# Decoder layer: two feed-forwards, attention, RWKV mixing and memory cross-attention

A Trainium2 kernel in Tile, and a series of changes to it. Each change is traced through the code, then its result is given.

The kernel runs one decoder layer on 256 tokens: a feed-forward, a mixing stage with attention and an RWKV branch, a cross-attention to a memory, and a second feed-forward. Weights arrive by DMA in pairs of 128-row chunks, ScalarE and VectorE split them into a high and a low float32r part, and TensorE multiplies them in three passes into PSUM banks of the tags `acc` (4 slots) and `two` (2 slots). Small tasks such as transposes, norms and softmaxes are generators that `bg.tick()` advances between the matmuls of a product. In the mixing stage most activations live in tag `t4` with 20 slots, while shorter-lived work uses tag `mk` with 6. Tile derives waits from the reads and writes of tiles, and a tile gets its slot at its first write.

## The inputs

The reference program's inputs, by name, type and shape:

~~~text
x: float32 [1, 256, 2048]
mem: float32 [1, 256, 2048]
ffn1_norm: float32 [1, 2048]
ffn1_w_gate: float32 [1, 2048, 5632]
ffn1_w_up: float32 [1, 2048, 5632]
ffn1_w_down: float32 [1, 5632, 2048]
mix_norm: float32 [1, 2048]
w_in: float32 [1, 2048, 8992]
attn_sinks: float32 [1, 16]
rwkv_mu: float32 [1, 3360]
rwkv_w0: float32 [1, 1024]
rwkv_w2: float32 [1, 64, 1024]
rwkv_a0: float32 [1, 1024]
rwkv_a2: float32 [1, 64, 1024]
rwkv_g2: float32 [1, 160, 1024]
rwkv_k_k: float32 [1, 16, 64]
rwkv_k_a: float32 [1, 16, 64]
rwkv_r_k: float32 [1, 16, 64]
rwkv_ln_w: float32 [1, 1024]
rwkv_ln_b: float32 [1, 1024]
w_proj_attn: float32 [1, 1024, 2048]
w_proj_rwkv: float32 [1, 1024, 2048]
w_out: float32 [1, 2048, 2048]
cross_norm: float32 [1, 2048]
mem_norm: float32 [1, 2048]
w_cross_q: float32 [1, 2048, 512]
w_cross_kv: float32 [1, 2048, 1024]
w_cross_o: float32 [1, 512, 2048]
ffn2_norm: float32 [1, 2048]
ffn2_w_gate: float32 [1, 2048, 5632]
ffn2_w_up: float32 [1, 2048, 5632]
ffn2_w_down: float32 [1, 5632, 2048]
final_norm: float32 [2048]
~~~

## The kernel

This version passes the check below. Parts that the changes do not touch are left out, as marked.

~~~python
from contextlib import ExitStack, contextmanager, nullcontext
import concourse.bass as bass
import concourse.tile as tile
from concourse import mybir
from concourse._compat import with_exitstack
F32 = mybir.dt.float32
F32R = mybir.dt.float32r
AF = mybir.ActivationFunctionType
ALU = mybir.AluOpType
AX = mybir.AxisListType
PSUM = bass.MemoryType.PSUM
DRAM = bass.MemoryType.DRAM
P = 128
T = 256
D = 2048
DFF = 5632
KD = D // P
EPS = 1e-6
GN_EPS = 64e-5
NEG = -1e30
DECAY = 0.6065306597126334
ATTN_W, KV_W, RW = 1024, 256, 1024
C_RW = ATTN_W + 2 * KV_W
C_GATE = C_RW + 3360
KU = 2
UP, DOWN = 2.0**40, 2.0**-40
GROUPS = ((0, 4), (4, 4), (8, 3))
N4 = 20
NMK = 6
AHEAD, LOADED = 2, 4
RAW = 3
SEVEN = (0, 2, 4)
EARLY = tuple(q for q in range(max(SEVEN)) if q not in SEVEN)
SEVEN_DOWN = (2, 4)
def down_pairs(group):
    return (0,) if group == len(GROUPS) - 1 else (0, 2)
class Act:
    def __init__(self, hi, lo, per):
        self.parts, self.per, self.done = (hi, lo), per, set()
    def at(self, part, c, n=None):
        t, i = self.parts[part][c // self.per], c % self.per
        return t[:, i, :] if n is None else t[:, i : i + n, :]
class Interleave:
    def __init__(self):
        self.groups, self.seen = {}, set()
    def group(self, name, limit):
        self.groups[name] = (limit, [])
    def spawn(self, name, steps):
        self.groups[name][1].append(steps)
    def tick(self):
        for limit, queue in self.groups.values():
            for steps in queue[:limit]:
                if next(steps, self) is self:
                    queue.remove(steps)
    def until(self, met):
        for _ in range(10000):
            if met():
                return
            self.tick()
        raise RuntimeError("nothing brings it about")
    def drain(self):
        self.until(lambda: not any(q for _, q in self.groups.values()))
def feed_forward_plan(wg, wu, wd):
    for gi, (j0, nj) in enumerate(GROUPS):
        for j in range(j0, j0 + nj):
            if j == 0:
                for w in (wg, wu):
                    yield w, 0, KD, j * 512, 512
            else:
                yield (wg, wu), 0, KD, (j * 512, j * 512), SEVEN
        for n in (0, 2):
            if n in down_pairs(gi):
                yield (wd, wd), 4 * j0, 4 * nj, (n * 512, n * 512 + 512), SEVEN_DOWN
            else:
                for m in (n, n + 1):
                    yield wd, 4 * j0, 4 * nj, m * 512, 512
def weight_plan(a):
    w = {n: v[0] for n, v in a.items() if "_w_" in n or n.startswith("w_")}
    yield from feed_forward_plan(w["ffn1_w_gate"], w["ffn1_w_up"], w["ffn1_w_down"])
    yield None
    w_in = w["w_in"]
    cols = [ATTN_W, 0, 512]
    for c in cols:
        yield w_in, 0, KD, c, 512
    yield w_in, 0, KD, C_RW + 3 * RW, 288
# ... lines 86 to 102 left out
    for n in range(4):
        yield w["w_cross_o"], 0, 4, n * 512, 512
    yield None
    yield from feed_forward_plan(w["ffn2_w_gate"], w["ffn2_w_up"], w["ffn2_w_down"])
@with_exitstack
def decoder_layer(ctx: ExitStack, tc: tile.TileContext, a: dict, out: bass.AP):
    nc = tc.nc
    act, dve, pool, pe = nc.scalar, nc.vector, nc.gpsimd, nc.tensor
    cpool = ctx.enter_context(tc.tile_pool(name="const", bufs=1))
    xtp = ctx.enter_context(tc.tile_pool(name="xt", bufs=1))
    wp = ctx.enter_context(tc.tile_pool(name="w", bufs=3))
    stat = ctx.enter_context(tc.tile_pool(name="stat", bufs=3))
    ps = ctx.enter_context(tc.tile_pool(name="ps", bufs=3, space=PSUM))
    dram = ctx.enter_context(tc.tile_pool(name="dram", bufs=1, space=DRAM))
    bg = Interleave()
    bg.group("const", 1)
    bg.group("feat", 1)
    bg.group("attn", 2)
    bg.group("ew", 1)
    bg.group("inverse", 1)
    bg.group("chain", 3)
    bg.group("norm", 1)
    bg.group("mem", 1)
    def f32(x):
        return x.bitcast(F32)
    def acc():
        return ps.tile([P, 512], F32, tag="acc", name="acc", bufs=4)[:]
    def two():
        return ps.tile([P, 2, 512], F32, tag="two", name="two", bufs=2)
    def by_turns(products):
        prev = None
        for args in products:
            with tc.issue_after(prev.ins) if prev else nullcontext():
                prev = pe.matmul(*args, start=True, stop=True)
    def turn(blocks):
        prev = None
        for to, src in blocks:
            with tc.issue_after(prev.ins) if prev else nullcontext():
                prev = pe.transpose(to, src, ident[:])
    def wait_for(name):
        while name not in bg.seen:
            yield
    def idle(n):
        for _ in range(n):
            yield
    ones = cpool.tile([P, P], F32, name="ones")
    pool.memset(ones[:], 1.0)
    idle_bank = acc()
    for _ in range(11):
        pe.matmul(idle_bank[:, :P], ones[:], ones[:], start=True, stop=True)
    def select(out, in_, pattern, op, fill, base, mult):
        pool.affine_select(
            out=out, in_=in_, pattern=pattern, compare_op=op, fill=fill, base=base,
            channel_multiplier=mult,
        )
    ident = cpool.tile([P, P], F32, name="ident")
    select(ident[:], ones[:], [[-1, P]], ALU.is_equal, 0.0, 0, 1)
    abias = cpool.tile([P, 2, P], F32, name="abias")
    pool.memset(abias[:], 0.0)
    select(abias[:, 0, :], abias[:, 0, :], [[1, P]], ALU.is_gt, NEG, 0, -1)
    select(abias[:, 1, :], abias[:, 1, :], [[-1, P]], ALU.is_ge, NEG, 0, 1)
    ups = cpool.tile([P, P], F32, name="ups")
    pool.memset(ups[:], UP)
    mask3 = cpool.tile([P, 3, P], F32, name="mask3")
# ... lines 167 to 169 left out
    mask_l = cpool.tile([P, P], F32, name="mask_l")
    select(mask_l[:], ups[:], [[-1, P]], ALU.is_gt, 0.0, 0, 1)
    bdones = cpool.tile([P, P], F32, name="bdones")
    bdmean = cpool.tile([P, P], F32, name="bdmean")
    bdup = cpool.tile([P, P], F32, name="bdup")
# ... lines 175 to 182 left out
    center = cpool.tile([P, P], F32, name="center")
    dve.tensor_tensor(center[:], ident[:], bdmean[:], ALU.subtract)
    keep = cpool.tile([P, 2, P], F32, name="keep")
    pool.memset(keep[:], 1.0)
    pool.memset(keep[:, :, 0:1], 0.0)
    sinks = cpool.tile([P, 16], F32, name="sinks")
    pool.dma_start(sinks[:], a["attn_sinks"].broadcast_to([P, 16]))
    def vectors(name, n, queue):
        v = cpool.tile([P, n], F32, name=name)
        queue.dma_start(v[:], a[name])
        return v
# ... lines 194 to 199 left out
    nk_k = cpool.tile([P, 8], F32, name="nk_k")
    ok_a = cpool.tile([P, 8], F32, name="ok_a")
    def late_vectors():
        yield from idle(20)
        dve.tensor_scalar(nk_k[:], k_k, -1.0, None, ALU.mult)
        dve.tensor_scalar(ok_a[:], k_a, -1.0, 1.0, ALU.mult, ALU.add)
    gneps = cpool.tile([P, 1], F32, name="gneps")
    pool.memset(gneps[:], GN_EPS)
    nhalf = cpool.tile([P, 2], F32, name="nhalf")
    pool.memset(nhalf[:], -0.5)
    junk_t = cpool.tile([P, 512], mybir.dt.bfloat16, name="junk")
    plan, items, ends = [], [], []
    for entry in weight_plan(a):
        if entry is None:
            ends.append(len(items))
            continue
        plan.append(entry)
        w, k0, nk, c0, n = entry
        for q in range(nk // KU):
            items.append((w, k0 + KU * q, c0, n, isinstance(w, tuple) and q in n))
    raws, parts, newest = {}, {}, {}
    at = {"item": 0, "product": 0, "pool": None}
    def paired(i):
        return isinstance(items[i][0], tuple)
    def load(i, pieces=None):
# ... lines 225 to 227 left out
        if paired(i):
            raw = raws[i] = at["pool"].tile(
                [P, 2 * KU, 512], F32, tag="raw2", name="raw2", bufs=RAW
            )
            rows = slice(k * P, (k + KU) * P)
            for v, c, to in zip(w, c0, (raw[:, 0:4:3], raw[:, 1:3])):
                newest["load"] = nc.sync.dma_start(
                    to, v[rows, c : c + 512].rearrange("(a p) n -> p a n", p=P)
# ... lines 236 to 239 left out
        if wide:
            raw = at["pool"].tile([P, m * KU, n], F32, tag="raw2", name="raw2", bufs=RAW)
        else:
            raw = wp.tile([P, KU, n], F32, tag="raw", name="raw", bufs=4)
# ... lines 244 to 251 left out
    def split_raw(raw, pieces):
        n = raw.shape[2]
        hi = wp.tile([P, KU, n], F32R, tag="hi", name="hi")
        lo = wp.tile([P, KU, n], F32R, tag="lo", name="lo")
        for s, how in pieces:
            with how():
                newest["act"] = act.copy(hi[:, s], raw[:, s])
            newest["dve"] = dve.tensor_tensor(lo[:, s], raw[:, s], f32(hi[:, s]), ALU.subtract)
        return [(hi[:, j, :], lo[:, j, :]) for j in range(KU)]
    @contextmanager
    def behind_weights():
        with tc.issue_after(newest["act"].ins), tc.issue_after(newest["dve"].ins):
            yield
    WHOLE = ((slice(0, KU), nullcontext),)
    ONE = ((slice(0, 1), nullcontext),)
    EACH = tuple((slice(j, j + 1), nullcontext) for j in range(KU))
    def sums(raw):
        sp = at["pool"]
        ta, tb = (wp.tile([P, KU, 512], F32, tag="raw", name="raw", bufs=4) for _ in range(2))
        hi = sp.tile([P, 4, 512], F32R, tag="thi", name="thi")
        lo = sp.tile([P, 4, 512], F32R, tag="tlo", name="tlo")
# ... lines 273 to 295 left out
    def cost(i):
        return 2 if paired(i) else 1
# ... lines 298 to 314 left out
    def product(x: Act, w, skew=False, paired=False):
        pw, _, nk, _, n = plan[at["product"]]
        assert pw.tensor is w.tensor
        at["product"] += 1
        if paired:
            b = two()
            o = [b[:, t] for t in range(2)]
        else:
            o = [acc() for _ in range(2)]
        skewed = range(nk - AHEAD * KU - KU, nk, KU) if skew else range(nk, nk)
        for k in range(0, nk - KU * len(skewed), KU):
            bg.until(lambda: all(k + i in x.done for i in range(KU)))
            u = next_item()
            for t in range(2):
                multiply(o[t][:, :n], x, u, k, t, nk)
                bg.tick()
        last = [(k, next_item()) for k in skewed]
        for t in range(2):
            for k, u in last:
                multiply(o[t][:, :n], x, u, k, t, nk)
        return o
    def times(o, x, w, first, last, **how):
        (xh, xl), (hi, lo) = x, w
        pe.matmul(o, xh, hi, start=first, stop=False, **how)
        pe.matmul(o, xh, lo, start=False, stop=False, **how)
        pe.matmul(o, xl, hi, start=False, stop=last, **how)
    def multiply(o, x, u, k, t, nk):
        s = slice(t * P, (t + 1) * P)
        for i in range(KU):
            times(
                o, [x.at(p, k + i)[:, s] for p in range(2)], u[i],
                k + i == 0, k + i == nk - 1,
            )
    def combinations(sp, x, seven, early, ready, tag, apart):
        n = 4 * len(seven) + 2 * len(early)
        parts = [sp.tile([P, n, P], F32R, tag=tag + e, name=tag + e) for e in ("hi", "lo")]
        c = {"parts": parts, "at": {}, "next": []}
        def work():
# ... lines 353 to 356 left out
            for q in sorted(seven + early):
                while not all(KU * q + i in x.done for i in range(KU)):
                    yield
                v = sp.tile([P, 2, 2, P], F32, tag="u", name="u", bufs=2)
                f = sp.tile([P, 4, P], F32, tag="u", name="u", bufs=2)
# ... lines 362 to 388 left out
    def product_pair(x: Act, c, w, four, seven, early, after, end, finish, first=()):
# ... lines 390 to 392 left out
        b, begun, late = {}, set(), nk // KU - 1
        def bank(to):
            if to in b:
                return
            for pair in PAIRS:
                if to in pair:
                    banks = two()
                    b.update((e, banks[:, i]) for i, e in enumerate(pair))
                    return
            b[to] = acc()
        for e in first:
            bank(e)
        def add(to, x_, w_, last):
            bank(to)
            times(b[to], x_, w_, to not in begun, last, skip_group_check=True)
            begun.add(to)
        def of_x(t, k):
            return [x.at(p, k)[:, t * P : (t + 1) * P] for p in range(2)]
        def of_c(q, i):
            return [p[:, c["at"][q] + i, :] for p in c["parts"]]
        p5 = "p8" if four else "p5"
        for q in range(late + 1):
# ... lines 415 to 417 left out
            if q in seven:
                bg.until(lambda: q in c["at"])
                (g0, g1, u1), (t1, t2, t3, t4) = next_item()
                done = q == max(seven)
                for i, p in enumerate((
                    ("p1", of_x(0, k), g0, done), ("p2", of_x(0, k + 1), g1, False),
                    ("p7", of_c(q, 2), t3, done), ("p6", of_c(q, 1), t2, done),
# ... lines 425 to 436 left out
            for i in range(KU):
                for to, t, j in (("p2", 0, 0), ("p4", 1, 0), ("p3", 0, 1), (p5, 1, 1)):
                    off = to == "p3" and q in early
                    ends = last and i == KU - 1
                    add(to, of_c(q, i) if off else of_x(t, k + i), u[i][j], ends)
                    if ends:
                        finish(to, b)
                    if t:
                        bg.tick()
    PAIRS = ("p6", "p7"), ("p5", "p3")
    def gate_up(sp, x, c, r, w):
        hb = sp.tile([P, 2, 512], F32, tag="hb", name="hb", bufs=2)
        u2, u3 = (sp.tile([P, 512], F32, tag="u", name="u", bufs=2) for _ in range(2))
        def after(b):
            act.copy(hb[:, 0], b["p1"])
        def end(b):
            dve.tensor_tensor(u2[:], b["p6"], hb[:, 0], ALU.add)
            dve.tensor_tensor(u3[:], b["p7"], u2[:], ALU.add)
            dve.tensor_tensor(u2[:], b["p5"], u2[:], ALU.add)
            while c["next"]:
                bg.spawn("feat", c["next"].pop())
        def finish(to, b):
            if to == "p2":
                dve.tensor_tensor(hb[:, 0], b["p2"], hb[:, 0], ALU.add)
                act.activation(hb[:, 0], hb[:, 0], AF.Silu, scale=r[0])
            elif to == "p4":
                dve.tensor_tensor(hb[:, 1], b["p4"], u3[:], ALU.add)
                act.activation(hb[:, 1], hb[:, 1], AF.Silu, scale=r[1])
            else:
                t, v = (0, u2) if to == "p3" else (1, u3)
                dve.tensor_tensor(v[:], b[to], v[:], ALU.add)
                dve.scalar_tensor_tensor(
                    hb[:, t], v[:], r[t], hb[:, t], ALU.mult, ALU.mult
# ... lines 470 to 472 left out
    def down(sp, h, c, w, xs, then):
        hb = sp.tile([P, 2, 512], F32, tag="hb", name="hb", bufs=2)
        u = sp.tile([P, 2, 512], F32, tag="hb", name="hb", bufs=2)
        def half(o, of, in1):
            dve.scalar_tensor_tensor(o, of, 0.5, in1, ALU.mult, ALU.add)
        def after(b):
            act.activation(hb[:, 0], b["p1"], AF.Copy, scale=0.5)
        def end(b):
            half(hb[:, 1], b["p6"], hb[:, 0])
            half(u[:, 0], b["p7"], hb[:, 1])
            half(hb[:, 1], b["p5"], hb[:, 1])
            half(u[:, 1], b["p5"], u[:, 0])
            bg.spawn("ew", residual())
        def residual():
            if then:
                yield from wait_for("halves")
                bg.seen.discard("halves")
            for t, v in enumerate((hb, u)):
                yield
                o = xs(t, 0, 2)
                dve.tensor_tensor(o, v[:].rearrange("p a n -> p (a n)"), o, ALU.add)
            for f in then:
                yield
                f()
        def finish(to, b):
            t, n = {"p2": (0, 0), "p4": (1, 0), "p3": (0, 1), "p8": (1, 1)}[to]
            half(xs(t, n, 1), b[to], xs(t, n, 1))
            if to == "p8" and then:
                bg.seen.add("halves")
        product_pair(
            h, c, w, True, SEVEN_DOWN, (), after, end, finish,
            ("p1", "p5"),
        )
    def feats(tok, cols=(0, P, 2 * P, 3 * P)):
        b = two()[:].rearrange("p a (c t) -> p (a c) t", t=T)
        turn(
            (b[:, i, t * P : (t + 1) * P], tok[:, t, col : col + P])
            for t in (1, 0) for i, col in enumerate(cols)
        )
        return b[:, : len(cols)]
    def split(x: Act, c, n, src):
        act.copy(x.at(0, c, n), src)
        dve.tensor_tensor(x.at(1, c, n), src, f32(x.at(0, c, n)), ALU.subtract)
        x.done |= set(range(c, c + n))
    class Norm:
        def __init__(self, gain, x=None):
            self.gain = gain
            self.r = None
            self.ss = stat.tile([P, 2, 4], F32, tag="ss", name="ss")
            self.x = x or Act(
                [xtp.tile([P, KD, T], F32R, tag="xhi", name="xhi")],
                [xtp.tile([P, KD, T], F32R, tag="xlo", name="xlo")], KD,
            )
        def block(self, n, src):
            b = feats(src)
            for j in range(4):
                c = 4 * n + j
# ... lines 530 to 536 left out
            yield
            with tc.issue_after(last.ins):
                for t in range(2):
                    act.activation(
                        junk_t[:], src[:, t, :], AF.Square, accum_out=self.ss[:, t, n : n + 1]
                    )
            if n == 3:
                yield
                self.r = rstd(self.ss[:])
        def features(self, n, src, total):
            for j in range(4):
                c = 4 * n + j
                g = self.gain[:, c : c + 1]
                last = act.activation(self.x.at(0, c), src[:, j, :], AF.Copy, scale=g)
                dve.scalar_tensor_tensor(
                    self.x.at(1, c), src[:, j, :], g, f32(self.x.at(0, c)),
                    ALU.mult, ALU.subtract,
                )
                self.x.done.add(c)
                if j % 2:
                    self.last = last
                    yield
            bg.spawn("ew", self.squares(n, src, total))
        def squares(self, n, src, total):
            with tc.issue_after(self.last.ins):
                act.activation(src, src, AF.Square)
            yield
            if n:
                dve.tensor_tensor(total, total, src, ALU.add)
            if n < 3:
                return
# ... lines 568 to 571 left out
            for t in range(2):
                for k in range(2):
                    pe.matmul(
                        b[:, t : t + 1], total[:, k, t * P : (t + 1) * P], ones[:, :1],
                        start=t + k == 0, stop=t + k == 2, skip_group_check=True,
                    )
            self.r = rstd(b[:, :2].unsqueeze(2))
    def rstd(ss):
        n = ss.shape[1]
        m = stat.tile([P, n], F32, tag="ms", name="ms")
        if ss.shape[2] > 1:
            dve.tensor_reduce(m[:], ss, AX.X, ALU.add)
            ss = m[:].unsqueeze(2)
        dve.tensor_scalar(m[:], ss[:, :, 0], 1.0 / D, EPS, ALU.mult, ALU.add)
        r = stat.tile([P, n], F32, tag="rs", name="rs")
        pool.tensor_tensor(r[:], m[:], nhalf[:, :n], ALU.pow)
        return [r[:, t : t + 1] for t in range(n)]
    def feed_forward(sp, x, norm: Norm, wg, wu, wd, done, begin_last=lambda: None, last=False):
        if last:
# ... lines 591 to 594 left out
            ):
                sp.tile(shape, dt, tag=tag, name=tag, bufs=bufs)
        c = combinations(sp, norm.x, SEVEN, EARLY, lambda: norm.r is not None, "c", 4)
        for gi, (j0, nj) in enumerate(GROUPS):
            h = Act(
                [sp.tile([P, 16, T], F32R, tag="hhi", name="hhi")],
                [sp.tile([P, 16, T], F32R, tag="hlo", name="hlo")], 16,
            )
            def transposed(hb, c):
                split(h, c, 4, feats(hb))
                yield
            for j in range(j0, j0 + nj):
# ... lines 607 to 614 left out
                hb = sp.tile([P, 2, 512], F32, tag="hb", name="hb", bufs=2)
# ... lines 616 to 644 left out
    def blk(d, n):
        return d[:, n * 512 : (n + 1) * 512].rearrange("(t p) n -> p t n", p=P)
    W = {n: v[0] for n, v in a.items() if n not in _LAID}
    x1d = dram.tile([T, D], F32, name="x1d")
    x3d = dram.tile([T, D], F32, name="x3d")
    md = dram.tile([T, D], F32, name="md")
    grd = dram.tile([T, D], F32, name="grd")
    ld = dram.tile([P, 32, P], F32, name="ld")
    xd = dram.tile([4, 32, 32, 32], F32, name="xd")
    xe = dram.tile([3, 32, 32, 32], F32, name="xe")
    def aligned(sp):
        sp.tile([P, 16], F32, name="shift")
    with tc.tile_pool(name="f1", bufs=1, reuse_waits="tile") as sp:
        aligned(sp)
        at["pool"] = sp
        x = sp.tile([P, 2, D], F32, name="x")
        def col(n):
            return x[:, :, n * 512 : (n + 1) * 512]
        n1 = Norm(g_ffn1)
        turned = [sp.tile([P, 4, T], F32, tag="hb", name="xt", bufs=2) for _ in range(2)]
        pair = sp.tile([P, 8, T], F32, tag="thi", name="xt")
# ... lines 666 to 681 left out
        def residual():
            yield from idle(40)
            for n in range(4):
                yield from idle(20)
                with tc.issue_after(newest["load"].ins):
                    nc.sync.dma_start(col(n), blk(W["x"], n))
        bg.spawn("chain", residual())
        hold = {}
        def done1(n):
            if n == 0:
                hold["n"] = Norm(g_mix)
            pool.dma_start(blk(x1d, n), col(n))
            bg.spawn("feat", hold["n"].block(n, col(n)))
        feed_forward(sp, x, n1, W["ffn1_w_gate"], W["ffn1_w_up"], W["ffn1_w_down"], done1)
        n2 = hold["n"]
        bg.drain()
        at["pool"] = None
    with tc.tile_pool(name="mx", bufs=1, reuse_waits="tile") as sp:
        aligned(sp)
        def t4(name, shape=(P, 4, T), dt=F32):
            return sp.tile(list(shape), dt, tag="t4", name=name, bufs=N4)
        def act_tiles(name, n):
            return Act(
                [t4(name + "hi", dt=F32R) for _ in range(n)],
                [t4(name + "lo", dt=F32R) for _ in range(n)], 4,
            )
        def scaled(pb, r, n=512):
            s = t4("tok", (P, 2, 512))
            for t in range(2):
                act.activation(s[:, t, :n], pb[t][:, :n], AF.Copy, scale=r[t])
            return s
        C4 = [0, P, 2 * P, 3 * P]
        def to_features(tok, dst, name):
            act.copy(dst[:], feats(tok))
            yield
            bg.seen.add(name)
# ... lines 718 to 720 left out
        def attend(kvs, qb):
            yield from wait_for("kv")
            yield from wait_for(f"q{kvs[0] // 2}")
            w, nk = P * (qb + 1), len(kvs)
            tq = slice(qb * P, qb * P + P)
            s = t4("s", (P, 2, 2 * nk, w))
            b = two()
            by_turns(
# ... lines 729 to 732 left out
                )
                for i, kv in enumerate(kvs) for c in range(2) for e in (1, 0)
            )
            bias = abias[:, 1 - qb :, :].rearrange("p a b -> p (a b)")
            s3 = s[:].rearrange("p e c w -> p (e c) w")
            n = 4 * nk
# ... lines 739 to 743 left out
            def each(name):
                return stat.tile([P, n], F32, tag=name, name=name)
            def by_head(v):
                return v[:].rearrange("p (e k c) -> p k e c", e=2, k=nk)
            m, nm, es, den = (each(name) for name in ("m", "nm", "es", "den"))
            dve.tensor_reduce(m[:], s3, AX.X, ALU.max)
            for i, kv in enumerate(kvs):
                mi = by_head(m)[:, i]
                dve.tensor_tensor(mi, mi, sink4[:, kv], ALU.max)
                dve.tensor_tensor(by_head(es)[:, i], sink4[:, kv], mi, ALU.subtract)
            dve.tensor_scalar(nm[:], m[:], -1.0, None, ALU.mult)
            yield
            act.activation(es[:], es[:], AF.Exp)
            for i in range(n):
                act.activation(
                    s3[:, i], s3[:, i], AF.Exp, bias=nm[:, i : i + 1],
                    accum_out=den[:, i : i + 1],
                )
            yield
            dve.tensor_tensor(den[:], den[:], es[:], ALU.add)
            dve.reciprocal(den[:], den[:])
            for i in range(n):
                dve.tensor_scalar(s3[:, i], s3[:, i], den[:, i : i + 1], None, ALU.mult)
            yield
            pt = t4("pt", (P, 2, 4, P))
            b = two()
            turn(
                (
                    b[:, o, (2 * e + c) * P : (2 * e + c + 1) * P],
                    s[:, e, c, o * P : o * P + P] if qb else s[:, e, 2 * o + c],
                )
                for e in (1, 0) for o in (1, 0) for c in (1, 0)
            )
            act.copy(pt[:].rearrange("p o i q -> p o (i q)"), b[:])
            yield
            b = acc()
            for o in range(2):
                i, kb = (0, o) if qb else (o, 0)
                for e in range(2):
                    pe.matmul(
                        b[64 * e : 64 * e + 64, 2 * i * P : 2 * (i + 1) * P],
                        vt[:, kb, kvs[i] * 64 : kvs[i] * 64 + 64],
                        pt[:, o, 2 * e : 2 * e + 2, :].rearrange("p c q -> p (c q)"),
                        start=o == 0, stop=i == 1 or kb == 1 or not qb, skip_group_check=True,
                    )
            n = 2 * nk
            b3 = b[:, : n * P].rearrange("p (c q) -> p c q", c=n)
            hi, lo = (ya.at(p, 2 * kvs[0], n)[:, :, tq] for p in range(2))
            act.copy(hi, b3)
            dve.tensor_tensor(lo, b3, f32(hi), ALU.subtract)
            if qb:
                ya.done |= {2 * kvs[0], 2 * kvs[0] + 1}
            if kvs[0] == 3:
                bg.seen.add("attn")
        def spawn_attention():
            for k in (0, 2):
                bg.spawn("attn", attend((k, k + 1), 0))
                for kv in (k, k + 1):
                    bg.spawn("attn", attend((kv,), 1))
        kd = t4("kd")
        vt = t4("vt", (P, 2, KV_W))
        pkv = product(n2.x, W["w_in"])
        kk2 = t4("tok", (P, 2, 512))
        for t in range(2):
            act.activation(
# ... lines 809 to 815 left out
        for h in range(2):
            tok = scaled(product(n2.x, W["w_in"]), n2.r)
            qt.append(t4("qt"))
            bg.spawn("feat", to_features(tok, qt[h], f"q{h}"))
            if h == 0:
                spawn_attention()
        def shifted(tok, cols, mus, outs, name):
            n = len(cols)
            p = sp.tile([P, 4, T + 1], F32, tag="p", name="p")
            pool.memset(p[:, :, 0:1], 0.0)
            act.copy(p[:, :n, 1:], feats(tok, cols))
            yield
            d = sp.tile([P, 4, T], F32, tag="d", name="d")
# ... lines 829 to 835 left out
            bg.seen.add(name)
        def columns(cols, n, mus, outs, name):
            tok = scaled(product(n2.x, W["w_in"]), n2.r, n)
            bg.spawn("feat", shifted(tok, cols, mus, outs, name))
        def columns4(tile_, m0, name):
            columns(C4, 512, [m0 + i for i in range(4)], [tile_[:, i, :] for i in range(4)], name)
        def halves(x):
            return x[:].rearrange("p c (b t) -> p (c b) t", b=2)
        xs = sp.tile([P, 3, T], F32, name="xs")
# ... lines 845 to 850 left out
        def decay_and_rate():
# ... lines 852 to 859 left out
            for h in range(2):
                cs.append(t4("cs"))
                aa.append(t4("aa"))
                for q in (0, 2):
                    b = two()
# ... lines 865 to 880 left out
            for h in range(2):
# ... lines 882 to 888 left out
                mid = stat.tile([P, 8], F32, tag="mid", name="mid")
# ... lines 890 to 893 left out
                dec.append(stat.tile([P, 4], F32, tag="dec", name="dec"))
# ... lines 895 to 898 left out
                e0.append(stat.tile([P, 8], F32, tag="e0", name="e0"))
# ... lines 900 to 1047 left out
        def room(name, shape):
            return sp.tile(list(shape), F32, tag="mk", name=name, bufs=NMK)
        def invert(h):
# ... lines 1051 to 1067 left out
            def several(products):
                for to, lhs, rhs in products:
                    pe.matmul(to, lhs, rhs, start=True, stop=True)
            def col(c, n):
                return slice(c * 256 + n * 32, c * 256 + n * 32 + 32)
            def heads(bank, rows, c):
                return bank[rows, c * 256 : c * 256 + 256].rearrange("p (n t) -> p n t", n=8)
# ... lines 1075 to 1122 left out
        def chain(h):
# ... lines 1124 to 1127 left out
            def at(j):
                return slice(j * P, (j + 1) * P)
            def of(j, e):
                return slice(j * P + 64 * e, j * P + 64 * e + 64)
            def wide(name):
                return sp.tile([P, 4 * P], F32, tag="half", name=name, bufs=5)
# ... lines 1134 to 1168 left out
            def solved(c):
                b = acc()
                for j in range(4):
                    for e in range(2):
                        pe.matmul(
                            b[:, of(j, e)], xb[h][c][:, 4 * e + j, :], u[c][:, of(j, e)],
                            start=j + e == 0, stop=True, **ek,
                        )
                sa[c] = wide("sa")
                act.copy(sa[c][:], b)
# ... lines 1179 to 1194 left out
            def turned():
                t = room("bk", (P, 2, 4 * P))
                b = two()
                for i, x in enumerate((bh, kh)):
                    for j in range(4):
                        pe.transpose(b[:, i, at(j)], x[:, j, at(0)], ident[:])
                act.copy(t[:], b[:])
                return t
# ... lines 1203 to 1215 left out
            for j in range(4):
                for i, v in ((1, vtok[h][:, 0]), (0, sa[0])):
                    pe.matmul(
                        b[:, at(j)], bk[:, i, at(j)], v[:, at(j)], start=j == 0 and i == 1,
                        stop=i == 0, **ek,
# ... lines 1221 to 1236 left out
        def finish(h):
            yield from wait_for(f"y{h}")
            for part in yr.parts:
                part.append(t4("yr", dt=F32R))
            g2 = room("g2", (P, 2, 4 * P))
            f4 = slice(4 * h * P, (4 * h + 4) * P)
            pool.memset(g2[:96, 1, :], 0.0)
            pool.dma_start(g2[:, 0, :], W["rwkv_g2"][:P, f4])
            pool.dma_start(g2[96:, 1, :], W["rwkv_g2"][P:, f4])
            y = yq[h]
            sq = room("sq", (P, 4, T))
            act.activation(sq[:], y[:], AF.Square)
            yield
            b = two()
            v = sq[:].rearrange("p (a c) t -> p a (c t)", a=2)
            for i in range(2):
                pe.matmul(b[:, i], bdmean[:], v[:, i], start=True, stop=True)
            act.activation(v, b[:], AF.Sqrt, bias=gneps[:])
            yield
# ... lines 1256 to 1260 left out
            for c in range(4):
                for m in range(2):
                    pe.matmul(
                        b[:, c], g2[:, m, c * P : (c + 1) * P], xg[:, m, :],
                        start=c % 2 + m == 0, stop=m == 1, **ek,
# ... lines 1266 to 1275 left out
        for h in range(2):
            rt.append(t4("rt"))
            columns4(rt[h], 4 * h, f"r{h}")
            bg.spawn("ew", receptances(h))
            bv.append(t4("bv"))
            columns4(bv[h], 16 + 4 * h, f"v{h}")
            bg.spawn("ew", values(h))
# ... lines 1283 to 1290 left out
        mt = act_tiles("mt", 4)
        def merged(m, n):
            yield from idle(4)
            split(mt, 4 * n, 4, feats(m))
            yield
        for n in range(4):
            g, m = t4("gl", (P, 2, 512)), t4("ml", (P, 2, 512))
            pool.dma_start(g[:], blk(grd, n))
            pool.dma_start(m[:], blk(md, n))
            pr = product(yr, W["w_proj_rwkv"])
            for t in range(2):
                dve.tensor_tensor(g[:, t, :], pr[t], g[:, t, :], ALU.mult)
                pool.tensor_tensor(m[:, t, :], g[:, t, :], m[:, t, :], ALU.add)
            bg.spawn("feat", merged(m, n))
        n3 = Norm(g_cross)
        nm_ = Norm(g_mem, act_tiles("me", 4))
        def memory():
            for n in range(4):
                s = room("mem", (P, 4, T))
                pool.dma_start(s[:], a["memT"][:, 4 * n : 4 * n + 4])
                if n == 0:
                    total = s
                yield from idle(3)
                yield from nm_.features(n, s[:], total[:])
        x2 = [t4("x2", (P, 2, 512)) for _ in range(4)]
        for n, s in enumerate(x2):
            pool.dma_start(s[:], blk(x1d, n))
            po = product(mt, W["w_out"])
            for t in range(2):
                dve.tensor_tensor(s[:, t, :], po[t], s[:, t, :], ALU.add)
            bg.spawn("feat", n3.block(n, s))
            if n == 0:
                bg.spawn("mem", memory())
        km, vm, qc = t4("km"), t4("vm", (P, 2, 512)), t4("qc")
        bg.until(lambda: hasattr(nm_, "r"))
        tok = scaled(product(nm_.x, W["w_cross_kv"]), nm_.r)
        bg.spawn("feat", to_features(tok, km, "km"))
        tok = scaled(product(n3.x, W["w_cross_q"]), n3.r)
        bg.spawn("feat", to_features(tok, qc, "qc"))
        pt = [t4("ptm") for _ in range(2)]
        SC = 128.0**-0.5
        def look_up(t):
            yield from wait_for("qc")
            ts = slice(t * P, (t + 1) * P)
            s = t4("sm")
            m = stat.tile([P, 4], F32, tag="m", name="m")
            nm = stat.tile([P, 4], F32, tag="nm", name="nm")
            den = stat.tile([P, 4], F32, tag="den", name="den")
            b4 = two()[:].rearrange("p a (h m) -> p (a h) m", h=2)
            for h in range(4):
                pe.matmul(b4[:, h], qc[:, h, ts], km[:, h, :], start=True, stop=True)
            dve.tensor_reduce(m[:], b4, AX.X, ALU.max)
            dve.tensor_scalar(nm[:], m[:], -SC, None, ALU.mult)
            for h in range(4):
                act.activation(
                    s[:, h, :], b4[:, h, :], AF.Exp, scale=SC, bias=nm[:, h : h + 1],
                    accum_out=den[:, h : h + 1],
                )
            yield
            dve.reciprocal(den[:], den[:])
            for i in range(4):
                dve.tensor_scalar(s[:, i, :], s[:, i, :], den[:, i : i + 1], None, ALU.mult)
            yield
            b = two()
            turn(
                (b[:, mb, i * P : (i + 1) * P], s[:, i, mb * P : (mb + 1) * P])
                for i in (3, 2, 1, 0) for mb in range(2)
            )
            for mb in range(2):
                act.copy(pt[mb][:, :, ts], b[:, mb].rearrange("p (h t) -> p h t", h=4))
            yield
        for t in range(2):
            bg.spawn("attn", look_up(t))
        pv = product(nm_.x, W["w_cross_kv"])
        for t in range(2):
            act.activation(vm[:, t, :], pv[t], AF.Copy, scale=nm_.r[t])
        bg.drain()
        oc = act_tiles("oc", 1)
        b4 = two()[:].rearrange("p a (h t) -> p (a h) t", h=2)
        for h in range(4):
            for mb in range(2):
                pe.matmul(
                    b4[:, h], vm[:, mb, h * P : (h + 1) * P], pt[mb][:, h, :],
                    start=mb == 0, stop=mb == 1,
                )
        split(oc, 0, 4, b4)
        n4 = Norm(g_ffn2)
        for n in range(4):
            po = product(oc, W["w_cross_o"])
            for t in range(2):
                dve.tensor_tensor(x2[n][:, t, :], po[t], x2[n][:, t, :], ALU.add)
            pool.dma_start(blk(x3d, n), x2[n][:])
            bg.spawn("feat", n4.block(n, x2[n]))
        bg.drain()
    with tc.tile_pool(name="f2", bufs=1, reuse_waits="tile") as sp:
        aligned(sp)
        at["pool"] = sp
        x = sp.tile([P, 2, D], F32, name="x")
        fins = []
        def fin(n):
            return fins[n // 2][:, n % 2]
        def gain():
            for n in range(4):
                if n % 2 == 0:
                    fins.append(wp.tile([P, KU, 512], F32, tag="raw", name="raw", bufs=4))
                cb = slice(n * 512, (n + 1) * 512)
                pool.dma_start(fin(n), a["final_norm"][cb].unsqueeze(0).broadcast_to([P, 512]))
                yield
        def reload():
            for n in range(4):
                cb = slice(n * 512, (n + 1) * 512)
                yield from idle(20)
                pool.dma_start(x[:, :, cb], blk(x3d, n))
        bg.spawn("const", reload())
        ss = stat.tile([P, 2, 4], F32, tag="ss", name="ss")
        def done2(n):
            for t in range(2):
                xs = x[:, t, n * 512 : (n + 1) * 512]
                act.activation(junk_t[:], xs, AF.Square, accum_out=ss[:, t, n : n + 1])
                if n < 3:
                    pool.tensor_tensor(xs, xs, fin(n), ALU.mult)
# ... lines 1412 to 1415 left out
        for t in range(2):
            r = rstd(ss[:, t : t + 1, :])[0]
            for n in range(4):
# ... lines 1419 to 1422 left out
                elif n == 1:
                    dve.tensor_scalar(xs, xs, r, None, ALU.mult)
                else:
                    act.activation(xs, xs, AF.Copy, scale=r)
            for cb, queue in ((slice(0, 1024), nc.sync), (slice(1024, 1536), act),
                              (slice(1536, 2048), nc.sync)):
                queue.dma_start(out[0, t * P : (t + 1) * P, cb], x[:, t, cb])
_LAID = ("xT", "memT", "g_first", "g_later", "v_rwkv")
_INS = [
    "x", "mem", "ffn1_norm", "ffn1_w_gate", "ffn1_w_up", "ffn1_w_down", "mix_norm", "w_in",
    "attn_sinks", "rwkv_mu", "rwkv_w0", "rwkv_w2", "rwkv_a0", "rwkv_a2", "rwkv_g2", "rwkv_k_k",
    "rwkv_k_a", "rwkv_r_k", "rwkv_ln_w", "rwkv_ln_b", "w_proj_attn", "w_proj_rwkv", "w_out",
# ... lines 1435 to 1437 left out
def kernel(**inputs):
# ... lines 1439 to 1446 left out
    def turned(v):
        return v[0].reshape(T, KD, P).transpose(2, 1, 0)
    def columns(names):
        return _np.concatenate([laid[n].reshape(-1, P) for n in names]).T
# ... lines 1451 to 1460 left out
    for name in laid:
        v = _np.ascontiguousarray(laid[name])
        arrays[f"in_{name}_dram"] = v
        args[name] = nc.dram_tensor(
            f"in_{name}_dram", v.shape, mybir.dt.from_np(v.dtype), kind="ExternalInput"
        ).ap()
    out = nc.dram_tensor("out_0_dram", (1, T, D), F32, kind="ExternalOutput").ap()
# ... lines 1468 to 1472 left out
~~~

## The check

Each version is built for the chip and then run in the instruction-level simulator with its race detector on. The run must end, and the outputs must be finite and agree with the reference within bounds. A version can fail by a data race (a PSUM bank conflict among them), a semaphore race, a deadlock, NaN or inf, wrong values, a read of memory that it has not written, or a refusal by the build. The simulator fills memory that was never written with NaN and refuses most reads of bytes that still belong to an earlier tile. Tile gives a tile its slot at its first write; tiles of one tag take their slots in the order in which the code first writes them, while other ready work may be reordered; a deadlock over slots is found when the kernel is built.

## Change 1, to the kernel above

~~~diff
--- before.py
+++ after.py
@@ -505,10 +505,9 @@
         )
     def feats(tok, cols=(0, P, 2 * P, 3 * P)):
         b = two()[:].rearrange("p a (c t) -> p (a c) t", t=T)
-        turn(
-            (b[:, i, t * P : (t + 1) * P], tok[:, t, col : col + P])
-            for t in (1, 0) for i, col in enumerate(cols)
-        )
+        for i, col in enumerate(cols):
+            for t in range(2):
+                pe.transpose(b[:, i, t * P : (t + 1) * P], tok[:, t, col : col + P], ident[:])
         return b[:, : len(cols)]
     def split(x: Act, c, n, src):
         act.copy(x.at(0, c, n), src)
~~~

In `feats`, the chained `turn` call, which took token half 1 first, becomes two plain loops of `pe.transpose` that go column by column with half 0 first and no `issue_after`. Two things are to be checked: whether all blocks of `b` that callers read are still written from the same parts of `tok`, and whether a `two` slot taken at the new first transpose can always be released.

`two()` gives two banks of 512 fp32 columns, viewed as four columns `i` of 256. The removed generator paired `b[:, i, t * P : (t + 1) * P]` with `tok[:, t, col : col + P]` for both `t` and every `col`. The new loops make the same pairs, eight for the default `cols`, each into 128 columns that no other transpose writes. The Trainium skill's PSUM page lets several transposes share a bank, because nothing accumulates. Callers read after the loops, and Tile holds the read behind all these writes.

Tag `two` has 2 slots, and the first transpose now needs only half 0. In `scaled`, half 1 comes from `pb[1]`, an `acc` bank whose matmuls use the same weight pairs `u` as those of `pb[0]`, so no new operand is wanted. In `gate_up`, half 0 ends at "p3" and half 1 at "p5", which share one `two` tile. That tile is first written earlier in the code and so already has its slot. The other callers, such as `merged` and `Norm.block`, likewise read halves that are written earlier in the code. The remaining transposes can run, the reader follows, and the slot is released.

Verdict: it passes the check.

Result: the version passed the check.

## Change 2, to the kernel above

This one passes the check and is taken as given; some later changes start from it.

~~~diff
--- before.py
+++ after.py
@@ -767,13 +767,11 @@
             yield
             pt = t4("pt", (P, 2, 4, P))
             b = two()
-            turn(
-                (
-                    b[:, o, (2 * e + c) * P : (2 * e + c + 1) * P],
-                    s[:, e, c, o * P : o * P + P] if qb else s[:, e, 2 * o + c],
-                )
-                for e in (1, 0) for o in (1, 0) for c in (1, 0)
-            )
+            for o in range(2):
+                for e in range(2):
+                    for c in range(2):
+                        src = s[:, e, c, o * P : o * P + P] if qb else s[:, e, 2 * o + c]
+                        pe.transpose(b[:, o, (2 * e + c) * P : (2 * e + c + 1) * P], src, ident[:])
             act.copy(pt[:].rearrange("p o i q -> p o (i q)"), b[:])
             yield
             b = acc()
~~~

## Change 3, on top of change 2

~~~diff
--- before.py
+++ after.py
@@ -134,11 +134,6 @@
         for args in products:
             with tc.issue_after(prev.ins) if prev else nullcontext():
                 prev = pe.matmul(*args, start=True, stop=True)
-    def turn(blocks):
-        prev = None
-        for to, src in blocks:
-            with tc.issue_after(prev.ins) if prev else nullcontext():
-                prev = pe.transpose(to, src, ident[:])
     def wait_for(name):
         while name not in bg.seen:
             yield
@@ -505,10 +500,9 @@
         )
     def feats(tok, cols=(0, P, 2 * P, 3 * P)):
         b = two()[:].rearrange("p a (c t) -> p (a c) t", t=T)
-        turn(
-            (b[:, i, t * P : (t + 1) * P], tok[:, t, col : col + P])
-            for t in (1, 0) for i, col in enumerate(cols)
-        )
+        for i, col in enumerate(cols):
+            for t in range(2):
+                pe.transpose(b[:, i, t * P : (t + 1) * P], tok[:, t, col : col + P], ident[:])
         return b[:, : len(cols)]
     def split(x: Act, c, n, src):
         act.copy(x.at(0, c, n), src)
@@ -1350,11 +1344,11 @@
                 dve.tensor_scalar(s[:, i, :], s[:, i, :], den[:, i : i + 1], None, ALU.mult)
             yield
             b = two()
-            turn(
-                (b[:, mb, i * P : (i + 1) * P], s[:, i, mb * P : (mb + 1) * P])
-                for i in (3, 2, 1, 0) for mb in range(2)
-            )
             for mb in range(2):
+                for i in range(4):
+                    pe.transpose(
+                        b[:, mb, i * P : (i + 1) * P], s[:, i, mb * P : (mb + 1) * P], ident[:]
+                    )
                 act.copy(pt[mb][:, :, ts], b[:, mb].rearrange("p (h t) -> p h t", h=4))
             yield
         for t in range(2):
~~~

The helper `turn` is removed; `feats` and `look_up` issue plain `pe.transpose` loops in a new order, and `look_up` copies each half of `b` after its four transposes. Two things are to be checked: whether every `act.copy` into `pt[mb]` follows all writes of the bank it reads, and whether unchained transposes from `feats` and `attend` leave the `two` slots free of a circular wait.

In `look_up`, `b` has two banks of 512 fp32 columns. Inside `for mb`, four transposes fill `i * P : (i + 1) * P` for `i` from 0 to 3, which is the whole bank, and only then comes `act.copy(pt[mb][:, :, ts], ...)`, which reads `b[:, mb]` alone. Tile makes it wait for those four. Transposes into bank 1 may overlap the copy of bank 0, since the Trainium skill's PSUM page counts only one shared bank as a collision. `feats` still pairs every `i` with both `t`, and its callers read after the loops.

Tag `two` has 2 slots. In `look_up` and `attend` the sources are parts of `s`, scaled one by one after `dve.reciprocal(den[:])`, which needs every `Exp` of that task. Once one part is ready, the others need only `dve.tensor_scalar` on SBUF tiles that hold their slots. In `feats`, half 1 is written earlier in the code, for instance in `scaled` from `acc` bank `pb[1]`. Any `two` tile behind it was first written earlier and has its slot. No partly filled tile waits for a later one, so each slot is handed on.

Verdict: it passes the check.

Result: the version passed the check.

## Change 4, on top of change 2

~~~diff
--- before.py
+++ after.py
@@ -505,10 +505,9 @@
         )
     def feats(tok, cols=(0, P, 2 * P, 3 * P)):
         b = two()[:].rearrange("p a (c t) -> p (a c) t", t=T)
-        turn(
-            (b[:, i, t * P : (t + 1) * P], tok[:, t, col : col + P])
-            for t in (1, 0) for i, col in enumerate(cols)
-        )
+        for i, col in enumerate(cols):
+            for t in range(2):
+                pe.transpose(b[:, i, t * P : (t + 1) * P], tok[:, t, col : col + P], ident[:])
         return b[:, : len(cols)]
     def split(x: Act, c, n, src):
         act.copy(x.at(0, c, n), src)
~~~

With `attend` already using plain loops, `feats` also drops `turn` and issues its transposes column by column, token half 0 first, without `issue_after`. Two things are to be checked: whether each block of `b` still receives the matching block of `tok` before its reader runs, and whether the `two` slots, now filled by unchained transposes in both `feats` and `attend`, can always be handed on.

`feats` writes `b[:, i, t * P : (t + 1) * P]` from `tok[:, t, col : col + P]` for each `i` and both `t`. With the default `cols` these are eight blocks of 128 fp32 columns, together the 1024 columns of a `two` tile. The old generator made the same pairs in another order. No block is written twice and these transposes add to nothing, so the order leaves the data alone. A caller's `act.copy(dst[:], feats(tok))` or `split` stands after the loops, and Tile orders it behind all eight.

Two kinds of partly filled tile can now hold the 2 slots of `two`. In `attend`, the missing blocks of `s` need `dve.tensor_scalar` after `dve.reciprocal(den[:])`: SBUF work on tiles that have slots. In `feats`, the missing half of `tok` is written earlier in the code. `scaled` takes it from `acc` bank `pb[1]`, and `gate_up` takes it from "p5", in a `two` tile first written earlier and so already in its slot. Neither kind waits for a `two` tile that lacks a slot. Both fill, are read and are released.

Verdict: it passes the check.

Result: the version passed the check.

## Change 5, on top of change 1

~~~diff
--- before.py
+++ after.py
@@ -1305,7 +1305,7 @@
         nm_ = Norm(g_mem, act_tiles("me", 4))
         def memory():
             for n in range(4):
-                s = room("mem", (P, 4, T))
+                s = t4("mem")
                 pool.dma_start(s[:], a["memT"][:, 4 * n : 4 * n + 4])
                 if n == 0:
                     total = s
~~~

With `feats` already unchained, the four `memory` tiles move from tag `mk`, with `NMK` slots, to tag `t4`, with `N4` slots. Two things are to be checked: whether `t4` can hold `mt`, `x2`, the `me` tiles and the `mem` tiles in first-write order without a circular wait, and whether `total` keeps its slot until the last matmul of `squares` has read it.

`mt` fills 8 slots of `t4`, and all four `product(mt, W["w_out"])` calls read it. `memory` starts after the first call and spends five ticks a block: three in `idle(3)`, two in `features`. A product ticks twice for each of its 8 weight pairs, so the fourth block reaches `features` at tick 19, in the third product, after `x2[2]` was loaded. Held then are 8 `mt`, 3 `x2`, 4 high and 3 low `me` tiles, `total` and the fourth `mem`: 20, all of `N4`. The low `me` tile that `dve.scalar_tensor_tensor` writes is the 21st.

The fourth `mem` is read by that same instruction. `total` waits for the fourth `squares`, spawned after it; so its slot is kept, and the second place holds. `me` waits for `w_cross_kv`, `x2` for `w_cross_o`. `mt` waits for the fourth product, whose `acc` banks are first written after `b` of that `squares`: `b[:, :2].unsqueeze(2)` has the two-dimensional form of `acc()`, and `b` needs `total`. The circle closes, and that product's weights stall in `hi` and `raw`.

Verdict: it deadlocks.

Result: the version deadlocked.

~~~text
DeadlockException: Deadlock detected!
Tile melo_10665 (needed by I-11089, InstTensorScalarPtr from kernel.py::550) is waiting for a slot of tag 't4' of pool 'mx' (bufs=20); all of that tag's slots are held by mehi_10658, mehi_10659, mehi_10660, mehi_10661, melo_10662, melo_10663, melo_10664, mem_10863, mem_11030, mthi_10286, mthi_10287, mthi_10288, mthi_10289, mtlo_10290, mtlo_10291, mtlo_10292, mtlo_10293, x2_10667, x2_10668, x2_10669.
Tile hi_11266 (needed by I-11268, InstTensorCopy from kernel.py::258) is waiting for a slot of tag 'hi' (without tag= or offset=, a tile's tag is its name) of pool 'w' (bufs=3); all of that tag's slots are held by hi_11188, hi_11206, hi_11229.
[cut]
~~~

## Change 6, to the kernel above

~~~diff
--- before.py
+++ after.py
@@ -1306,7 +1306,7 @@
         nm_ = Norm(g_mem, act_tiles("me", 4))
         def memory():
             for n in range(4):
-                s = room("mem", (P, 4, T))
+                s = t4("mem")
                 pool.dma_start(s[:], a["memT"][:, 4 * n : 4 * n + 4])
                 if n == 0:
                     total = s
~~~

The tiles into which `memory` loads `memT` are taken with `t4("mem")` instead of `room`, so they share the `N4` slots of tag `t4`. Two things are to be checked: whether no `t4` tile waits for a slot whose release depends on that tile, with `mt`, `x2` and `me` live, and whether `total` stays intact while `squares` adds the later blocks to it.

`t4` has `N4` = 20 slots. Eight belong to `mt` until the last of four `product(mt, W["w_out"])` calls has read it. A product ticks 16 times, two for each of 8 weight pairs; `memory`, spawned after the first call, needs five ticks a block. Its fourth block is loaded at tick 16 and enters `features` at tick 19, behind the load of `x2[2]`. The second and third `mem` tiles can leave through their `squares`. Left are 8 `mt`, 3 `x2`, 4 high and 3 low `me`, `total` and the fourth `mem`, which is 20. `dve.scalar_tensor_tensor` wants the fourth low `me` tile, the 21st.

That instruction reads the fourth `mem`, so this tile stays. The fourth `squares` comes after it and is the last user of `total`, which therefore stays intact but held. Its matmuls write `b`, two-dimensional like what `acc()` returns. Tiles of tag `acc` are first written in code order, so the fourth product, later in the code, cannot open its banks and `mt` stays. `me` and `x2` are read later still. Every holder waits on the tile that waits: a deadlock, with weights backed up in `hi` and `raw`.

Verdict: it deadlocks.

Result: the version deadlocked.

~~~text
DeadlockException: Deadlock detected!
Tile melo_10665 (needed by I-11089, InstTensorScalarPtr from kernel.py::551) is waiting for a slot of tag 't4' of pool 'mx' (bufs=20); all of that tag's slots are held by mehi_10658, mehi_10659, mehi_10660, mehi_10661, melo_10662, melo_10663, melo_10664, mem_10863, mem_11030, mthi_10286, mthi_10287, mthi_10288, mthi_10289, mtlo_10290, mtlo_10291, mtlo_10292, mtlo_10293, x2_10667, x2_10668, x2_10669.
Tile hi_11266 (needed by I-11268, InstTensorCopy from kernel.py::258) is waiting for a slot of tag 'hi' (without tag= or offset=, a tile's tag is its name) of pool 'w' (bufs=3); all of that tag's slots are held by hi_11188, hi_11206, hi_11229.
[cut]
~~~
